# Two-layer trunk: window attention, gated convolution, routed mixture of experts

A Trainium2 kernel in Tile, and a series of changes to it. Each change is traced through the code, then its result is given.

Each of two layers runs `mixer`, which normalises `x`, projects it, computes windowed attention and a gated three-tap convolution and adds their output projection to `x`; `moe` then gathers tokens for 32 experts by one-hot matmuls and adds their results back. Many large fp32 matmul operands are split into a high and a low `F32R` part, so that two or three products on `T` keep the precision. Weights stream through 42 slots of tag "t4", short-lived rows through 6 slots of tag "t2", and matmul results through eight PSUM banks: two each for tags "A", "B" and "C", one each for "D" and "F". Semaphores follow from the traced reads and writes of each tile, and `pin` holds chosen engines to program order. In the mixer's projection loop `step` interleaves projections, attention units and work that `pend` postpones until `flush`.

## The inputs

The reference program's inputs, by name, type and shape:

~~~text
x: float32 [1, 512, 1024]
norm_mix: float32 [2, 1024]
w_in: float32 [2, 1024, 2304]
attn_sink: float32 [2, 8]
conv_w: float32 [2, 3, 512]
norm_attn_out: float32 [2, 512]
norm_conv_out: float32 [2, 512]
w_out: float32 [2, 1024, 1024]
norm_ffn: float32 [2, 1024]
w_router_group: float32 [2, 1024, 4]
b_router_group: float32 [2, 4]
w_router_expert: float32 [2, 1024, 32]
b_router_expert: float32 [2, 32]
w_expert_gate: float32 [2, 32, 1024, 512]
w_expert_up: float32 [2, 32, 1024, 512]
w_expert_down: float32 [2, 32, 512, 1024]
norm_final: float32 [1024]
~~~

## The kernel

This version passes the check below. Parts that the changes do not touch are left out, as marked.

~~~python
from contextlib import ExitStack
import numpy as np
import concourse.bass as bass
import concourse.tile as tile
from concourse import mybir
from concourse._compat import with_exitstack
F32 = mybir.dt.float32
F32R = mybir.dt.float32r
BF16 = mybir.dt.bfloat16
I32 = mybir.dt.int32
AF = mybir.ActivationFunctionType
OP = mybir.AluOpType
AX = mybir.AxisListType
P = 128
D = 1024
S = 512
NT = S // P
ND = D // P
DEPTH = 2
H = 8
HD = 64
E = 32
G = 4
EG = 8
DE = 512
NEG = -1e30
EPS = 1e-6
ROPE = 16
HALF = 8
FAR = 65536.0
PAIRS = [r + HALF if r < HALF else r - HALF if r < ROPE else r for r in range(32)]
STATIC = 4
BLOCKS = [
# ... lines 34 to 48 left out
NBLK = len(BLOCKS)
RANK, BASE, SLOTS, OFF, FIRST = [], [], [], [], []
for _b, _blk in enumerate(BLOCKS):
# ... lines 52 to 59 left out
    assert _o == P
assert sorted(RANK) == list(range(E)) and min(SLOTS) == 32 and RANK[:STATIC] == list(range(STATIC))
GROUPS = [(0, 1), (2,), (3, 4), (5, 6), (7, 8), (9, 10), (11, 12), (13,)]
GROUP_OF = {b: j for j, g in enumerate(GROUPS) for b in g}
WHOLE = 3
SUMS = {3: [0], 4: [1, 2], 5: [3, 4]}
MAXB = 32
NROW = 3 + 2 * E
def tiles_of(off, n):
    out = []
    while n:
        w = 128 if n >= 128 else 64 if n >= 64 else 32
        out.append((off, w))
        off, n = off + w, n - w
    return out
# ... lines 75 to 80 left out
C_N = _n
M_N = 2 * S + 3 * P
def shape_constants():
    c = np.zeros((P, C_N), np.float32)
    def put(name, v):
        a, b = _cols[name]
        c[:len(v), a:b] = v
# ... lines 88 to 110 left out
    pos = np.arange(S, dtype=np.float32)
    inv = np.float32(500000.0) ** (-np.arange(0, ROPE, 2, dtype=np.float32) / np.float32(ROPE))
    ang = pos[:, None] * inv[None, :].astype(np.float32)
    cos, sin = np.cos(ang).astype(np.float32), np.sin(ang).astype(np.float32)
    m[:, :S] = 1.0
    for b in (0, HD):
        for d in range(HALF):
            for r, sign in ((b + d, -1.0), (b + d + HALF, 1.0)):
                m[r, :S] = cos[:, d]
                m[r, S:2 * S] = sign * sin[:, d]
    qi, kj = np.arange(P)[:, None], np.arange(3 * P)[None, :]
    m[:, 2 * S:2 * S + 3 * P] = np.where(np.abs(kj - P - qi) <= P, 0.0, NEG)
    return np.concatenate([c, m], axis=1)
OSPLIT = [(kh, n, kk) for kh in (1, 0) for n in range(2) for kk in range(2)]
STEP = "P P K P S s T0 e T1 t1 n P R t0 w P P V v P P"
LATE = 1
PIN_MOE = NBLK
PINNED = "TG"
HEAD = ("T00 T01 T02 T03 T10 H00 T11 H01 T12 w0 H02 T13 H03 P00 T20 T30 H10 T21 T31 H11 T22 T32 H12 T23 T33 H13 w1 "
        "P01 c0 c1 c2 c3 P10 P11")
HEAD1 = ("f0 f1 f2 w0 T00 T10 H00 T01 T11 H01 f3 T02 T12 H02 T03 T13 H03 w1 P00 T20 T30 H10 T21 T31 H11 P10 "
         "T22 T32 H12 T23 T33 H13 c0 c1 c2 c3 P01 P11")
TURNS = ["BBCCDFBB", "BBBBCCBB"]
AHEAD = [2, 3]
BANKS = [["DF", "AA", "CC", "DF"], ["DF", "AA", "BB", "CC"]]
R_ATT, R_CNV, R_W, R_F, R_L = 0, 4, 8, 20, 28
N4 = 42
N2 = 6
KEEP_MIX, KEEP_OUT, KEEP_ROUTE, KEEP_FIRST, KEEP_SECOND, KEEP_PARTS, KEEP_LATE, KEEP_MOE = 28, 27, 5, 6, 8, 18, 20, 15
class Engine:
    def __init__(self, tc, engine):
        self.tc, self.engine, self.pinned = tc, engine, False
    def __getattr__(self, name):
        fn = getattr(self.engine, name)
        return (lambda *args, **kw: self.tc.keep_in_program_order(fn(*args, **kw))) if self.pinned else fn
@with_exitstack
def trunk(ctx, tc, x_d, norm_mix, w_in, attn_sink, conv_w, norm_attn_out, norm_conv_out, w_out,
          norm_ffn, w_rg, b_rg, w_re, b_re, w_gate, w_up, w_down, norm_final, consts, out, overflow=True):
    nc = tc.nc
    V, A, T, GP = (Engine(tc, e) for e in (nc.vector, nc.scalar, nc.tensor, nc.gpsimd))
    ctx.enter_context(tc.manual_schedule(engines={mybir.EngineType.SP}))
    fix = ctx.enter_context(tc.tile_pool(name="fix", bufs=1))
    t4p = ctx.enter_context(tc.tile_pool(name="t4", bufs=N4))
    t2p = ctx.enter_context(tc.tile_pool(name="t2", bufs=N2))
    smp = ctx.enter_context(tc.tile_pool(name="sm", bufs=1))
    psp = ctx.enter_context(tc.tile_pool(name="ps", bufs=2, space=bass.MemoryType.PSUM))
    def t4(shape, dt=F32):
        return t4p.tile(list(shape), dt, name="t4", tag="t4")
    def t2(shape, dt=F32):
        return t2p.tile(list(shape), dt, name="t2", tag="t2")
    def ps(tag, shape=(P, 512)):
        return psp.tile(list(shape), F32, name=tag, tag=tag, bufs=1 if tag in "DF" else 2)
    def small(name, shape, dt=F32, bufs=1):
        return smp.tile(list(shape), dt, name=name, tag=name, bufs=bufs)
    def f(ap):
        return ap.bitcast(F32)
    todo = []
    live = {}
    mem = {"held": 0, "keep": KEEP_MIX, "routed": -1, "experts": False}
    expert_of = {}
    def rows(w, n):
        return w.rearrange("(k p) c -> p k c", p=P)
    def load(key, shape, src, gate=-1):
        todo.append((key, shape, src, gate))
    FT = [("k", 4), ("v", 5), (("q", 0), 0)]
# ... lines 176 to 179 left out
    for l in range(DEPTH):
# ... lines 181 to 190 left out
        for blk in range(NBLK):
# ... lines 192 to 195 left out
            for kq, nm, w, o in part:
                load((nm, l, o, kq), (P, 2, DE), (w, l, o, kq * 256, kq * 256 + 256), l if o >= STATIC else -1)
            for kq in range(4):
                for o in os:
                    load(("d", l, o, kq), (P, D), (w_down, l, o, kq * P, kq * P + P), l if o >= STATIC else -1)
    load(("gz",), (P, D), norm_final[None, :].broadcast_to([P, D]))
    todo.reverse()
    def expert(l, o):
        if (l, o) not in expert_of:
            expert_of[l, o] = nc.values_load(
                perm[l][o:o + 1, 0:1], engines=[mybir.EngineType.SP], min_val=0, max_val=E - 1,
                skip_runtime_bounds_check_because="a permutation of the experts' numbers")
        return expert_of[l, o]
    perm = {}
    def room(key):
        return max(mem["keep"], KEEP_MIX) if key[0] in ("in", "rope", "mask", "out") and mem["experts"] else mem["keep"]
    def pump(most=10 ** 6):
        while most and todo and mem["held"] < N4 - room(todo[-1][0]) and todo[-1][3] <= mem["routed"]:
            key, shape, src, _ = todo.pop()
            if isinstance(src, tuple):
                w, l, o, k0, k1 = src
                if o < STATIC:
                    src = w[l, o][k0:k1]
                else:
                    src = w[l][bass.ds(expert(l, o), 1), k0:k1, :].rearrange("o p f -> (o p) f")
                if len(shape) == 3:
                    src = src.rearrange("(p i) c -> p i c", i=2)
            t = t4(shape)
            nc.sync.dma_start(t[:, S:S + 3 * P] if key[0] == "mask" else t, src)
            live[key] = t
            mem["held"] += 1
            most -= 1
    def keep(n):
        mem["keep"] = n
        pump()
    def done(key):
        del live[key]
        mem["held"] -= 1
        pump()
    x = fix.tile([P, NT, D], F32, name="x")
    cst = fix.tile([P, C_N], F32, name="cst")
    nmix = DEPTH * ND
    npar = nmix + DEPTH * R_L
    par = t2([npar, P])
    sink = fix.tile([P, DEPTH, H], F32, name="sink")
    rb = fix.tile([P, DEPTH, G + E], F32, name="rb")
    wr = fix.tile([P, DEPTH, ND, G + E], F32, name="wr")
    def load_x(t):
        nc.sync.dma_start(x[:, t], x_d[0, t * P:(t + 1) * P, :])
    load_x(0)
    nc.sync.dma_start(cst[:, :P], consts[:, :P])
    nc.sync.dma_start(par[:nmix, :], norm_mix.rearrange("l (r p) -> (l r) p", p=P))
    load_x(1)
    pump(1)
    for t in range(2, NT):
        load_x(t)
    pump(5)
    nc.sync.dma_start(cst[:, P:], consts[:, P:C_N])
    gf = fix.tile([P, DEPTH, ND], F32, name="gf")
    for l in range(DEPTH):
        nc.sync.dma_start(gf[:, l].rearrange("p (c i) -> p c i", i=2), norm_ffn[l].rearrange("(c p i) -> p c i", p=P, i=2))
        b = nmix + l * R_L
        for src, o, n in ((norm_attn_out, R_ATT, 4), (norm_conv_out, R_CNV, 4), (norm_ffn, R_F, ND)):
            nc.sync.dma_start(par[b + o:b + o + n, :], src[l].rearrange("(r p) -> r p", p=P))
        nc.sync.dma_start(par[b + R_W:b + R_W + 12, :], conv_w[l].rearrange("t (r p) -> (t r) p", p=P))
    nc.sync.dma_start(sink, attn_sink[None].broadcast_to([P, DEPTH, H]))
    pump(6)
    nc.sync.dma_start(rb[:, :, :G], b_rg[None].broadcast_to([P, DEPTH, G]))
    nc.sync.dma_start(rb[:, :, G:], b_re[None].broadcast_to([P, DEPTH, E]))
    for l in range(DEPTH):
        nc.sync.dma_start(wr[:, l, :, :G], w_rg[l].rearrange("(k p) e -> p k e", p=P))
        nc.sync.dma_start(wr[:, l, :, G:], w_re[l].rearrange("(k p) e -> p k e", p=P))
    pump()
    def C(name):
        a, b = _cols[name]
        return cst[:, a:b]
    ident, iota = C("id"), C("iota")
    gx = fix.tile([P, DEPTH, ND], F32, name="gx")
    onesf = fix.tile([P, 1], F32, name="onesf")
    V.memset(onesf, 1.0 / 512)
    mhalf = fix.tile([P, 4], F32, name="mhalf")
    V.memset(mhalf, -0.5)
    onesb = fix.tile([P, P], BF16, name="onesb")
    V.memset(onesb, 1.0)
    manyb = fix.tile([P, E], BF16, name="manyb")
    V.memset(manyb, float(E))
    trib = fix.tile([P, P], BF16, name="trib")
    prm = fix.tile([P, npar], F32, name="prm")
    tr = fix.tile([P, NT, 2], F32, name="tr")
    def pin(*engines):
        for e in (V, A, T, GP):
            e.pinned = e in engines
    def late_parameters():
        was = [e for e in (V, A, T, GP) if e.pinned]
        pin(V, T)
        V.tensor_copy(trib, C("tri"))
        V.tensor_copy(tr[:, :, 0], C("tok"))
        pp = ps("F", (P, P))
        T.transpose(pp[:, :npar], par, ident[:npar, :npar])
        V.tensor_copy(prm, pp[:, :npar])
        pin(*was)
    def mixer_norms():
        pp = ps("F", (P, P))
        T.transpose(pp[:, :nmix], par[:nmix], ident[:nmix, :nmix])
        V.tensor_copy(gx.rearrange("p l k -> p (l k)"), pp[:, :nmix])
    def router_weights():
        for l in range(DEPTH):
            was = [e for e in (V, A, T, GP) if e.pinned]
            pin(V, *was)
            V.tensor_tensor(wr[:, l], wr[:, l], prm[:, nmix + l * R_L + R_F:nmix + l * R_L + R_F + ND, None].to_broadcast([P, ND, G + E]),
                            op=OP.mult)
            pin(*was)
    def transpose4(dst, srcs):
        for n, s in enumerate(srcs):
            T.transpose(dst[:, n * P:(n + 1) * P], s, ident)
    def rstd_of(mean, o, engine=GP):
        engine.tensor_scalar(o, mean, EPS, None, op0=OP.add)
        GP.tensor_tensor(o, o, mhalf[:, :o.shape[1]], op=OP.pow)
        return o
    def row_rstd(t, o=None):
        ss = small("ss", [P, 1], bufs=4)
        junk = t2([P, D], BF16)
        A.activation(junk, x[:, t], AF.Square, scale=D ** -0.5, accum_out=ss)
        return rstd_of(ss, small("rstd", [P, 1], bufs=8) if o is None else o)
    def halves_rstd(p):
        ss = small("ssh", [P, 2], bufs=4)
        for n in range(2):
            A.activation(t2([P, 512], BF16), p[n], AF.Square, scale=D ** -0.5, accum_out=ss[:, n:n + 1])
        o = small("rstd", [P, 1], bufs=8)
        GP.tensor_scalar(o, ss[:, 0:1], ss[:, 1:2], EPS, op0=OP.add, op1=OP.add)
        GP.tensor_tensor(o, o, mhalf[:, 0:1], op=OP.pow)
        return o
    def split(src, scale, hi, lo, engine=V):
        if scale is None:
            A.activation(hi, src, AF.Copy)
            engine.tensor_sub(lo, src, f(hi))
        else:
            A.activation(hi, src, AF.Copy, scale=scale)
            V.scalar_tensor_tensor(lo, src, scale, f(hi), op0=OP.mult, op1=OP.subtract)
    def chunk(t, k):
        c = k // 2
        return x[:, t, c * 256:(c + 1) * 256].rearrange("p (q i) -> p i q", i=2)[:, k % 2]
    wsp = {}
    def wsplit(l, n):
        hi, lo = t4([P, ND, P], F32R), t4([P, ND, P], F32R)
        split(live["in", l, n], None, hi, lo, GP if n < 2 and n + l else V)
        wsp[n] = (hi, lo)
        done(("in", l, n))
    def mixer(l, before):
        b0 = nmix + l * R_L
        g_att, g_cnv = prm[:, b0 + R_ATT:b0 + R_ATT + 4], prm[:, b0 + R_CNV:b0 + R_CNV + 4]
        cw = prm[:, b0 + R_W:b0 + R_W + 12].rearrange("p (t c) -> p t c", t=3)
        hhi, hlo = ([t4([P, 2, S], F32R) for _ in range(ND // 2)] for _ in range(2))
        pin(V, A, T)
        def proj(n, p, k0, k1, s=slice(0, S)):
            hi, lo = wsp[n]
            for k in range(k0, k1):
                a, b = hhi[k // 2][:, k % 2, s], hlo[k // 2][:, k % 2, s]
                T.matmul(p[:, s], hi[:, k], a, start=k == 0, stop=False)
                T.matmul(p[:, s], hi[:, k], b, start=False, stop=False)
                T.matmul(p[:, s], lo[:, k], a, start=False, stop=k == ND - 1)
        pp, hp = {}, {}
        rsv = small("rsv", [P, 3, NT])
        tags = list(TURNS[l])
        def stage(what, a, b):
            if what == "f":
                p = before(a)
                if p:
                    A.activation(x[:, a, :512], p[0], AF.Copy)
                    V.tensor_copy(x[:, a, 512:], p[1])
            elif what == "T":
                key = a // 2, b
                if key not in hp:
                    hp[key] = ps(tags.pop(0), (P, 2, 2 * P))
                for i in range(2):
                    T.transpose(hp[key][:, i, a % 2 * P:(a % 2 + 1) * P], x[:, a, (2 * b + i) * P:(2 * b + i + 1) * P], ident)
            elif what == "H":
                p, s = hp.pop((a, b)), slice(a * 2 * P, (a + 1) * 2 * P)
                for i in range(2):
                    split(p[:, i], gx[:, l, 2 * b + i:2 * b + i + 1], hhi[b][:, i, s], hlo[b][:, i, s])
            elif what == "w":
                wsplit(l, a)
            elif what == "P":
                if a not in pp:
                    pp[a] = ps("A")
                proj(a, pp[a], 0, ND, slice(b * 256, b * 256 + 256))
            else:
                A.activation(t2([P, D], BF16), x[:, a], AF.Square, scale=D ** -0.5, accum_out=rsv[:, 0, a:a + 1])
                if a == NT - 1:
                    rstd_of(rsv[:, 0], rsv[:, 1])
                    GP.tensor_mul(rsv[:, 2], rsv[:, 1], rsv[:, 1])
        if l == 0:
            mixer_norms()
        for what in (HEAD, HEAD1)[l].split():
            stage(what[0], int(what[1]), int((what + "0")[2]))
        pin()
        rope, mask = live["rope", l], live["mask", l][:, S:S + 3 * P]
        sq_row = live["mask", l][:, :S]
        cos, sin = rope[:, 0], rope[:, 1]
        st, q = {}, {}
        k2, kl = (t4([P, 2, S], F32R) for _ in range(2))
        v2 = t4([P, NT, 2, 2, HD], F32R)
        yc = [t4([P, 2, S]) for _ in range(2)]
        ya = [t4([P, 2, S]) for _ in range(2)]
        SM, PT, Y = {}, {}, {}
        def half(n):
            return slice(n * HD, (n + 1) * HD)
        pend = []
        def flush():
            while pend:
                pend.pop(0)()
        def normed():
            w = ps("C")
            for t in range(NT):
                T.matmul(w[:, t * P:(t + 1) * P], rsv[:, 1, t:t + 1].to_broadcast([P, P]), ident, start=t == 0,
                         stop=t == NT - 1, skip_group_check=True)
            V.tensor_mul(cos, cos, w)
            V.tensor_mul(sin, sin, w)
            A.activation(sq_row, w, AF.Square)
        pend.append(normed)
        def roped(p, scale, use):
            a, b = t2([P, S]), t2([P, S])
            A.activation(a, p, AF.Copy, scale=scale)
            def rest():
                V.stream_shuffle(b, a, PAIRS)
                GP.tensor_mul(a, a, cos)
                V.tensor_mul(b, b, sin)
                V.tensor_add(a, a, b)
                use(a)
            pend.append(rest)
        def take_k(a):
            for g in range(2):
                r, o = half(g), half(1 - g)
                A.activation(k2[r, g], a[r], AF.Copy)
                V.tensor_sub(kl[r, g], a[r], f(k2[r, g]))
                GP.tensor_copy(k2[o, g], f(k2[r, g]))
                GP.tensor_copy(kl[o, g], f(kl[r, g]))
        def take_q(j, a):
            q[j] = t4([P, 2, S], F32R)
            for hf in range(2):
                r, o = half(hf), half(1 - hf)
                A.activation(q[j][r, hf], a[r], AF.Copy)
                V.tensor_sub(q[j][o, hf], a[r], f(q[j][r, hf]))
        def take_v(a):
            w = ps("A")
            transpose4(w, [a[:, t * P:(t + 1) * P] for t in range(NT)])
            w = w.rearrange("p (t g c) -> p t g c", t=NT, g=2)
            for t in range(NT):
                split(w[:, t], rsv[:, 1, t:t + 1], v2[:, t, :, 0], v2[:, t, :, 1])
        def take(what, p):
            if what == "k":
                roped(p, 1.0, take_k)
            elif what == "v":
                a = t2([P, S])
                A.activation(a, p, AF.Copy)
                pend.append(lambda: take_v(a))
            elif what[0] == "q":
                roped(p, HD ** -0.5, lambda a: take_q(what[1], a))
            elif what[0] == "u":
                st["u"] = t2([P, S])
                V.tensor_mul(st["u"], p, sq_row)
            elif what[0] == "c":
                cu = t4([P, S + 2])
                GP.memset(cu[:, 0:1], 0.0)
                GP.memset(cu[:, S + 1:S + 2], 0.0)
                c, v = what[1], st["u"]
                V.tensor_mul(cu[:, 1:S + 1], p, v)
                A.activation(v, cu[:, 1:S + 1], AF.Copy, scale=cw[:, 1, c:c + 1])
                V.scalar_tensor_tensor(v, cu[:, 0:S], cw[:, 0, c:c + 1], v, op0=OP.mult, op1=OP.add)
                V.scalar_tensor_tensor(v, cu[:, 2:S + 2], cw[:, 2, c:c + 1], v, op0=OP.mult, op1=OP.add)
            else:
                c = what[1]
                V.tensor_mul(yc[c // 2][:, c % 2], p, st["u"])
                sums("c", c, yc[c // 2][:, c % 2])
        ssp = ps("F", (P, 2, NT))
        sqs = t4([P, 2, S])
        def sums(kind, c, y):
            n = 0 if kind == "c" else 1
            if c == 0:
                A.activation(sqs[:, n], y, AF.Square)
                return
            sq = t2([P, S])
            A.activation(sq, y, AF.Square)
            GP.tensor_add(sqs[:, n], sqs[:, n], sq)
            if c < 3:
                return
            def rest():
                for t in range(NT):
                    T.matmul(ssp[:, n, t:t + 1], sqs[:, n, t * P:(t + 1) * P], onesf, start=n == 0 and t == 0,
                             stop=True, skip_group_check=True)
            pend.append(rest)
        def half_rstd(n):
            if n not in rr_of:
                flush()
                o = small("rr", [P, NT], bufs=2)
                if n:
                    rstd_of(ssp[:, n], o, V)
                else:
                    V.tensor_mul(o, ssp[:, n], rsv[:, 2])
                    rstd_of(o, o, V)
                    V.tensor_mul(o, o, rsv[:, 1])
                rr_of[n] = o
            return rr_of[n]
        def span(i):
            return max(i - 1, 0), min(i + 1, NT - 1)
        def scores(u):
            j, i = u
            k0, k1 = span(i)
            w = (k1 - k0 + 1) * P
            nb = small("nb", [P, 4, 2], bufs=3)
            sm = t4([P, 2, 3 * P])
            sp = []
            for hf in range(2):
                s = ps("C")
                g, qs, ks = j // 2, slice(i * P, (i + 1) * P), slice(k0 * P, (k1 + 1) * P)
                T.matmul(s[:, :w], q[j][:, hf, qs], k2[:, g, ks], start=True, stop=False)
                T.matmul(s[:, :w], q[j][:, hf, qs], kl[:, g, ks], start=False, stop=True)
                sp.append(s)
            SM[u] = (sm, nb, sp)
        def greatest(u):
            j, i = u
            k0, k1 = span(i)
            w, m0 = (k1 - k0 + 1) * P, (k0 - i + 1) * P
            sm, nb, sp = SM[u]
            for hf in range(2):
                h = 2 * j + hf
                V.tensor_tensor_reduce(sm[:, hf, :w], sp[hf][:, :w], mask[:, m0:m0 + w], 1.0,
                                       sink[:, l, h:h + 1], OP.add, OP.max, nb[:, 0, hf:hf + 1])
            V.tensor_scalar(nb[:, 1], nb[:, 0], -1.0, None, op0=OP.mult)
            V.tensor_add(nb[:, 3], sink[:, l, 2 * j:2 * j + 2], nb[:, 1])
        def exps(u):
            k0, k1 = span(u[1])
            w = (k1 - k0 + 1) * P
            sm, nb, _ = SM[u]
            for hf in range(2):
                A.activation(sm[:, hf, :w], sm[:, hf, :w], AF.Exp, bias=nb[:, 1, hf:hf + 1],
                             accum_out=nb[:, 2, hf:hf + 1])
            A.activation(nb[:, 3], nb[:, 3], AF.Exp)
        def normalise(u):
            k0, k1 = span(u[1])
            w = (k1 - k0 + 1) * P
            sm, nb, _ = SM[u]
            V.tensor_add(nb[:, 2], nb[:, 2], nb[:, 3])
            V.reciprocal(nb[:, 2], nb[:, 2])
            for hf in range(2):
                V.tensor_scalar(sm[:, hf, :w], sm[:, hf, :w], nb[:, 2, hf:hf + 1], None, op0=OP.mult)
        def turn(u, hf):
            k0, k1 = span(u[1])
            n = k1 - k0 + 1
            if hf == 0:
                PT[u] = t4([P, 2, 3 * P], F32R), t4([P, 2, 3 * P], F32R), {}
            w = PT[u][2][hf] = ps("B")
            transpose4(w, [SM[u][0][:, hf, b * P:(b + 1) * P] for b in range(n)])
        def turned(u, hf):
            k0, k1 = span(u[1])
            n = k1 - k0 + 1
            split(PT[u][2][hf][:, :n * P], None, *(m[:, hf, :n * P] for m in PT[u][:2]))
            if hf:
                del SM[u]
        def values(u):
            j, i = u
            k0, k1 = span(i)
            hi, lo, _ = PT.pop(u)
            y, g = ps("D", (P, 2, P)), j // 2
            Y[u] = y
            for b in range(k1 - k0 + 1):
                c = slice(b * P, (b + 1) * P)
                T.matmul(y, v2[:, k0 + b, g].rearrange("p a c -> p (a c)"), hi[:, :, c], start=b == 0, stop=False,
                         skip_group_check=True)
                T.matmul(y[:HD], v2[:, k0 + b, g, 0], lo[:, :, c], start=False, stop=b == k1 - k0, skip_group_check=True)
        def valued(u):
            j, i = u
            y, s = Y.pop(u), slice(i * P, (i + 1) * P)
            yl = small("yl", [P, P])
            for hf in range(2):
                A.activation(yl[half(hf)], y[HD:, hf], AF.Copy)
                V.tensor_add(ya[j // 2][half(hf), j % 2, s], y[:HD, hf], yl[half(hf)])
            if i == NT - 1:
                sums("a", j, ya[j // 2][:, j % 2])
                del q[j]
        units = {}
        for j in range(4):
            for i in range(NT):
                units[4 + 4 * j + i] = (j, i)
        def step(n, parts, ahead, before):
            a, b = units.get(n), units.get(n - 1)
            for what in STEP.split():
                m = what[0]
                if m == "P":
                    parts.pop(0)()
                elif m == "K":
                    before()
                elif m == "R" and n != 1:
                    flush()
                elif m == "w":
                    ahead()
                elif m in "Ssen" and a:
                    {"S": scores, "s": greatest, "e": exps, "n": normalise}[m](a)
                elif m in "Tt" and b:
                    {"T": turn, "t": turned}[m](b, int(what[1]))
                elif m in "Vv" and b:
                    {"V": values, "v": valued}[m](b)
        wo, rr_of, yhi, ylo = {}, {}, {}, {}
        def ysplit(kh, c):
            n = c // 2
            if c % 2 == 0:
                yhi[kh, n], ylo[kh, n] = (t4([P, 2, S], F32R) for _ in range(2))
            y, g = ((ya, g_att), (yc, g_cnv))[kh]
            split(y[n][:, c % 2], g[:, c:c + 1], yhi[kh, n][:, c % 2], ylo[kh, n][:, c % 2])
        def osplit(kh, n, kk):
            hi, lo = t4([P, 2, S], F32R), t4([P, 2, S], F32R)
            split(live["out", l, kh, n, kk], None, hi, lo, GP)
            wo[kh, n, kk] = (hi, lo)
            done(("out", l, kh, n, kk))
        nf = len(FT)
        PINS = [dict(T=T, V=V, A=A, G=GP)[c] for c in PINNED]
        pin(*PINS)
        def last():
            pass
        for n in range(nf):
            p = pp[n] if n in pp else ps("A")
            def ahead():
                if n + 2 < nf:
                    pin(*(PINS if n >= 2 else [V, A, T]))
                    wsplit(l, n + 2)
                    pin(*PINS)
                else:
                    osplit(*OSPLIT[n + 2 - nf])
                if l == 0 and n == 2:
                    late_parameters()
                if l == 0 and n == 10:
                    router_weights()
            def part(k):
                if n not in pp:
                    proj(n, p, k, k + 1)
                if n == nf - 1 and k > 4:
                    ysplit(1, k - 5)
            step(n, [lambda k=k: part(k) for k in range(ND)], ahead, last)
            def last(n=n, p=p):
                take(FT[n][0], p)
                del wsp[n]
# ... lines 637 to 640 left out
        def out_part(kh, n, t, rr):
            p = ps("A")
            s = slice(t * P, (t + 1) * P)
            def part(k0, k1):
                for k in range(k0, k1):
                    hi, lo = wo[kh, n, k // 2]
                    yh, yl = (m[kh, k // 2][:, k % 2, s] for m in (yhi, ylo))
                    T.matmul(p, yh, hi[:, k % 2], start=k == 0, stop=False)
                    T.matmul(p, yh, lo[:, k % 2], start=False, stop=False)
                    T.matmul(p, yl, hi[:, k % 2], start=False, stop=k == 3)
                if k1 == 4:
                    xs = x[:, t, n * 512:(n + 1) * 512]
                    V.scalar_tensor_tensor(xs, p, rr()[:, t:t + 1], xs, op0=OP.mult, op1=OP.add)
            return part
        def out_group(*a):
            out_part(*a)(0, 4)
        groups = [(1, n, t) for n in range(2) for t in range(NT)]
        for n in range(nf, nf + 4):
            parts = []
            for _ in range(2):
                part = out_part(*groups.pop(0), lambda: half_rstd(0))
                parts += [lambda k=k, part=part: part(k, k + 1) for k in range(4)]
            step(n, parts, lambda: osplit(*OSPLIT[n + 2 - nf]), lambda: ysplit(0, n - nf) if n < nf + 3 else None)
        done(("mask", l))
        pin()
        ysplit(0, 3)
        def ra():
            return half_rstd(1)
# ... lines 669 to 672 left out
        for t in range(e):
            out_group(0, 0, t, ra)
            if t:
# ... lines 676 to 680 left out
                rt.ranks(t - 1)
                for kh in range(2 if t - 1 < e - 2 else 0):
                    rt.gather(t - 1, kh)
            out_group(0, 1, t, ra)
            rt.mean(t)
        pin(T, A, GP)
        part = out_part(0, 0, e, ra)
        part(0, 2)
# ... lines 689 to 691 left out
        part(2, 4)
        pin(T, A, GP, V)
        for kh in range(2):
            rt.logits(e - 1, kh)
# ... lines 696 to 713 left out
        rt.ranks(e)
        counts(rt.st)
        rt.gather(e - 1, 1)
        for kh in range(2):
            rt.gather(e, kh)
        return rt.st
    def router(l):
        L = small("L", [P, NT, G + E])
# ... lines 722 to 734 left out
        class rt:
            def mean(t, n=None):
                if n is None:
                    row_rstd(t, tr[:, t, 1:2])
                    return
                junk = t2([P, 512], BF16)
                A.activation(junk, x[:, t, n * 512:(n + 1) * 512], AF.Square, scale=D ** -0.5, accum_out=ss2[:, n:n + 1])
                if n:
                    o = tr[:, t, 1:2]
                    GP.tensor_scalar(o, ss2[:, 0:1], ss2[:, 1:2], EPS, op0=OP.add, op1=OP.add)
                    GP.tensor_tensor(o, o, mhalf[:, 0:1], op=OP.pow)
            def turn(t, kh):
                p = ps("B")
                transpose4(p, [x[:, t, (kh * 4 + k) * P:(kh * 4 + k + 1) * P] for k in range(4)])
                xp[t, kh] = p
            def taken(t, kh, engine=A):
                xt[t, kh] = t2([P, 4, P])
                p = xp.pop((t, kh)).rearrange("p (k t) -> p k t", k=4)
                if engine is A:
                    A.activation(xt[t, kh], p, AF.Copy)
                else:
                    V.tensor_copy(xt[t, kh], p)
            def logits(t, kh):
                if not lg:
                    lg.append(ps("C", (P, NT, G + E)))
                w = xt.pop((t, kh))
                for k in range(4):
                    T.matmul(lg[0][:, t], w[:, k], wr[:, l, kh * 4 + k], start=t == 0 and kh == 0 and k == 0,
                             stop=kh == 1 and k == 3, skip_group_check=True)
            def choose(t):
                V.scalar_tensor_tensor(L[:, t], lg[0][:, t], tr[:, t, 1:2], rb[:, l], op0=OP.mult, op1=OP.add)
                w = small("w4", [P, 2, G], bufs=2)
                V.tensor_reduce(v[:, 0, t:t + 1], L[:, t, :G], axis=AX.X, op=OP.max)
                V.scalar_tensor_tensor(w[:, 0], L[:, t, :G], v[:, 0, t:t + 1], rev, op0=OP.is_ge, op1=OP.mult)
                V.tensor_reduce(v[:, 3, t:t + 1], w[:, 0], axis=AX.X, op=OP.max)
                V.tensor_scalar(w[:, 1], rev, v[:, 3, t:t + 1], 1.0, op0=OP.is_equal, op1=OP.subtract)
                V.scalar_tensor_tensor(me[:, t].rearrange("p (g e) -> p g e", g=G),
                                       w[:, 1, :, None].to_broadcast([P, G, EG]), -NEG,
                                       L[:, t, G:].rearrange("p (g e) -> p g e", g=G), op0=OP.mult, op1=OP.add)
                V.max(m8[:, t], me[:, t])
                V.max_index(i8[:, t], m8[:, t], me[:, t])
                V.tensor_scalar(oh1[:, t], io32, i8[:, t, 0:1], None, op0=OP.is_equal)
                V.scalar_tensor_tensor(ab[:, t], io32, i8[:, t, 1:2], oh1[:, t], op0=OP.is_equal, op1=OP.add)
            def ranks(t):
                V.tensor_scalar(far[:, t], ab[:, t, :n0], -FAR, FAR, op0=OP.mult, op1=OP.add)
                for u in range(t):
                    T.matmul(rk[:, t], onesb, ab[:, u], start=u == 0, stop=False)
                T.matmul(rk[:, t], trib, ab[:, t], start=t == 0, stop=True)
                for e in range(n0):
                    V.tensor_scalar(oh[:, t, OFF[e]:OFF[e] + SLOTS[e]], iota[:, :SLOTS[e]], rk[:, t, e:e + 1],
                                    far[:, t, e:e + 1], op0=OP.subtract, op1=OP.is_equal)
                V.tensor_scalar(oh2[:, t], io32, i8[:, t, 1:2], None, op0=OP.is_equal)
            def gather(t, kh):
                if t == 0:
                    pg[kh] = ps("FC"[kh], (P, 4, P))
                for k in range(4):
                    T.matmul(pg[kh][:, k], chunk(t, kh * 4 + k), oh[:, t], start=t == 0 and k == 0,
                             stop=t == NT - 1, skip_group_check=True)
            st = dict(ranks=ranks, gather=gather, pg=pg, L=L, v=v, oh1=oh1, oh2=oh2, wk=wk, me=me, ge=ge, rks=rks, gt=gt, ab=ab, m8=m8, oh=oh, rk=rk)
        return rt
    def counts(q):
        ab = q["ab"]
        a0 = _cols["rank"][0]
        p = ps("B", (P, 4 + E))
        kc, kr = p[:, :4], p[:, 4:]
        T.matmul(kc[:E, 0:1], ident[:E, :E], cst[:E, a0 + 1:a0 + 2], start=True, stop=False)
        for t in range(NT):
            T.matmul(kc[:E, 0:1], ab[:, t], manyb[:, 0:1], start=False, stop=t == NT - 1)
        T.matmul(kr[:E], C("first")[:E], C("force")[:E], start=True, stop=False)
        for t in range(NT):
            T.matmul(kr[:E], manyb, ab[:, t], start=False, stop=t == NT - 1)
        q.update(kc=kc, kr=kr)
# ... lines 807 to 844 left out
        def col(n):
            return v[:, n, :]
# ... lines 847 to 885 left out
        def col(n):
            return v[:, n, :]
# ... lines 888 to 912 left out
        def col(n):
            return v[:, n, :]
# ... lines 915 to 994 left out
    def moe(l, before):
# ... lines 996 to 998 left out
        def onehot(j):
            b, w = GROUPS[j][0], len(GROUPS[j]) * P
            sq = small("sq", [P, 2, NT], bufs=2)
            GP.tensor_scalar(sq, q["v"][:, 16:18, :], -float(b * P), None, op0=OP.add)
            oh = t4([P, NT, 2 * P], F32R)
            io = iota[:, :w]
            for t in range(NT):
                V.tensor_scalar(oh[:, t, :w], io, sq[:, 0, t:t + 1], None, op0=OP.is_equal)
                V.scalar_tensor_tensor(oh[:, t, :w], io, sq[:, 1, t:t + 1], f(oh[:, t, :w]), op0=OP.is_equal, op1=OP.add)
            ohq[j] = oh
        def gather1(b, c0, c1):
            if c0 == 0:
                hg[b] = t4([P, ND, P])
            j = GROUP_OF[b]
            s = (b - GROUPS[j][0]) * P
            for c in range(c0, c1, 2):
                p = ps("B", (P, 2, P))
                for cc in range(2):
                    for t in range(NT):
                        T.matmul(p[:, cc], chunk(t, c + cc), f(ohq[j][:, t, s:s + P]), start=t == 0, stop=t == NT - 1)
                for cc in range(2):
                    A.activation(hg[b][:, c + cc], p[:, cc], AF.Copy, scale=g_ffn[:, c + cc:c + cc + 1])
        def parts(t):
            xt = x[:, t].rearrange("p (c q i) -> p c i q", c=4, i=2)
            hi, lo = t4([P, 4, 2, P], F32R), t4([P, 4, 2, P], F32R)
            A.activation(hi, xt, AF.Copy)
            V.tensor_sub(lo, xt, f(hi))
            q["xs"][t] = [m.rearrange("p c i q -> p (c i) q") for m in (hi, lo)]
        def gather(j, c):
            b, w = GROUPS[j][0], len(GROUPS[j]) * P
            if c % 4 == 0:
                hg.setdefault(b, []).append(t4([P, 4, 2 * P]))
            p = ps("B", (P, 2, 2 * P))
            for cc in range(2):
                for t in range(NT):
                    for i in range(2):
                        T.matmul(p[:, cc, :w], q["xs"][t][i][:, c + cc], ohq[j][:, t, :w], start=t == 0 and i == 0,
                                 stop=t == NT - 1 and i == 1)
            for cc in range(2):
                A.activation(hg[b][c // 4][:, c % 4 + cc, :w], p[:, cc, :w], AF.Copy, scale=g_ffn[:, c + cc:c + cc + 1])
        def hidden(b, k):
            if b < WHOLE:
                return hg[b][:, k]
            b0 = GROUPS[GROUP_OF[b]][0]
            return hg[b0][k // 4][:, k % 4, (b - b0) * P:(b - b0 + 1) * P]
        def table():
            tab = st["tab"] = t2([P, NT, NROW], F32R)
            V.tensor_copy(tab[:, :, 0:2], tr)
            V.tensor_sub(tab[:, :, 2], tr[:, :, 1], f(tab[:, :, 1]))
            V.tensor_copy(tab[:, :, 3:3 + E], st["gt"])
            V.tensor_sub(tab[:, :, 3 + E:], st["gt"], f(tab[:, :, 3:3 + E]))
        def rows_of(j):
            w = len(GROUPS[j]) * P
            p = ps("B", (P, 2 * P))
            for t in range(NT):
                T.matmul(p[:NROW, :w], st["tab"][:, t], ohq[j][:, t, :w], start=t == 0, stop=t == NT - 1)
            st["rows"] = t2([NROW, 2 * P])
            A.activation(st["rows"][:, :w], p[:NROW, :w], AF.Copy)
        def slots(j):
            m = len(GROUPS[j])
            p = ps("B", (P, 2, 2 + E))
            for n in range(m):
                T.matmul(p[:, n], st["rows"][:, n * P:(n + 1) * P], C("sel")[:NROW], start=True, stop=True)
            g = small("tg", [P, 2, 3], bufs=4)
            V.tensor_copy(g[:, :m, :2], p[:, :m, :2])
            for n, b in enumerate(GROUPS[j]):
                tg[b] = g[:, n]
                for o in range(FIRST[b], FIRST[b] + len(BLOCKS[b])):
                    for s, w in tiles_of(OFF[o], SLOTS[o]):
                        V.tensor_copy(g[s:s + w, n, 2:3], p[s:s + w, n, 2 + o:3 + o])
# ... lines 1069 to 1112 left out
        def combine(b, t, tags="DF"):
            yhi, ylo, gm = yy[b]
            for n in range(2):
                s = slice(n * 512, (n + 1) * 512)
                p = ps(tags[n])
                T.matmul(p, gm[:, t * P:(t + 1) * P], yhi[:, s], start=True, stop=False)
                T.matmul(p, gm[:, t * P:(t + 1) * P], ylo[:, s], start=False, stop=True)
                V.tensor_add(x[:, t, s], x[:, t, s], p)
        sums = {}
        def begin(t):
            sums[t] = [ps(tag) for tag in BANKS[l][t]]
            for n in range(2):
                T.matmul(sums[t][n], ident, x[:, t, n * 512:(n + 1) * 512], start=True, stop=False)
        def finish(t):
            yhi, ylo, gm = yy[NBLK - 1]
            if t not in sums:
                begin(t)
            for n in range(2):
                s = slice(n * 512, (n + 1) * 512)
                T.matmul(sums[t][n], gm[:, t * P:(t + 1) * P], yhi[:, s], start=False, stop=False)
                T.matmul(sums[t][n], gm[:, t * P:(t + 1) * P], ylo[:, s], start=False, stop=True)
            return sums[t]
# ... lines 1135 to 1141 left out
        def rest():
            route(l, q)
            onehot(0)
            st["gt"] = gates(q)
            table()
        def first():
            gather1(1, 0, 2)
            rows_of(0)
            gather1(1, 2, 4)
            slots(0)
        def both(*what):
            return lambda: [fn() for fn in what]
        def all_parts():
            mem["keep"] = KEEP_PARTS
            for t in range(NT):
                parts(t)
# ... lines 1158 to 1201 left out
    def nothing(t):
        pass
# ... lines 1204 to 1219 left out
_INS = ["x", "norm_mix", "w_in", "attn_sink", "conv_w", "norm_attn_out", "norm_conv_out", "w_out", "norm_ffn",
        "w_router_group", "b_router_group", "w_router_expert", "b_router_expert", "w_expert_gate", "w_expert_up",
        "w_expert_down", "norm_final"]
_OUTS = [((1, S, D), "float32")]
def build(shapes, **kw):
    import concourse.bacc as _bacc
    nc = _bacc.Bacc("TRN2", target_bir_lowering=False, num_devices=1)
    args = []
    for name in _INS + ["consts"]:
        args.append(nc.dram_tensor(f"in_{name}_dram", shapes[f"in_{name}_dram"], F32, kind="ExternalInput").ap())
    for i, (shape, dtype) in enumerate(_OUTS):
        args.append(nc.dram_tensor(f"out_{i}_dram", shape, mybir.dt.from_np(np.dtype(dtype)), kind="ExternalOutput").ap())
    with tile.TileContext(nc, schedule_with_timeline_sim=True) as tc:
        trunk(tc, *args, **kw)
    return nc
def kernel(**inputs):
    from concourse.bass_utils import run_bass_kernel_spmd as _run
    arrays = {f"in_{name}_dram": np.ascontiguousarray(inputs[name]) for name in _INS}
    arrays["in_consts_dram"] = shape_constants()
    nc = build({k: a.shape for k, a in arrays.items()})
    res = _run(nc, [arrays], core_ids=[0])
    return res.results[0]["out_0_dram"]
~~~

## The check

Each version is built for the chip and then run in the instruction-level simulator with its race detector on. The run must end, and the outputs must be finite and agree with the reference within bounds. A version can fail by a data race (a PSUM bank conflict among them), a semaphore race, a deadlock, NaN or inf, wrong values, a read of memory that it has not written, or a refusal by the build. The simulator fills memory that was never written with NaN and refuses most reads of bytes that still belong to an earlier tile. Tile gives a tile its slot at its first write; tiles of one tag take their slots in the order in which the code first writes them, while other ready work may be reordered; a deadlock over slots is found when the kernel is built.

## Change 1, to the kernel above

~~~diff
--- before.py
+++ after.py
@@ -338,11 +338,11 @@
     wsp = {}
     def wsplit(l, n):
         hi, lo = t4([P, ND, P], F32R), t4([P, ND, P], F32R)
-        split(live["in", l, n], None, hi, lo, GP if n < 2 and n + l else V)
+        split(live["in", l, n], None, hi, lo, GP if n < 2 else V)
         wsp[n] = (hi, lo)
         done(("in", l, n))
     def mixer(l, before):
-        b0 = nmix + l * R_L
+        b0 = l * R_L
         g_att, g_cnv = prm[:, b0 + R_ATT:b0 + R_ATT + 4], prm[:, b0 + R_CNV:b0 + R_CNV + 4]
         cw = prm[:, b0 + R_W:b0 + R_W + 12].rearrange("p (t c) -> p t c", t=3)
         hhi, hlo = ([t4([P, 2, S], F32R) for _ in range(ND // 2)] for _ in range(2))
~~~

The change runs the low-part subtraction of layer 0's first `wsplit` on `GP` instead of `V`, and drops `nmix` from `b0` in `mixer`. Two things are to be checked: whether the `GP` subtraction in `split` reads `hi` only after `A` has written it, and whether the columns of `prm` that `g_att`, `g_cnv` and `cw` take from `b0` hold the parameters of those names.

`wsplit` calls `split` with a `scale` of `None`, so `A.activation(hi, src, AF.Copy)` writes `hi`, and `engine.tensor_sub(lo, src, f(hi))` reads the same tile through a bitcast. Only `n` = 0 in layer 0 moves to `GP`. The operands are `t4` tiles in SBUF, which `GP` can reach, and the traced read of `hi` after its write becomes a semaphore wait. This place holds.

`late_parameters` copies the transpose of `par` into `prm`, so column r holds row r of `par`. Rows 0 to 15 are `norm_mix`, since `nmix` is 16; the loads with `b = nmix + l * R_L` start at row 16.

In layer 0 `b0` is now 0. `g_att` is columns 0:4 and `g_cnv` columns 4:8, all `norm_mix`; `cw` is columns 8:20, eight of layer 1's `norm_mix` and four of `norm_attn_out`. In layer 1 `b0` is 28, so `g_att` and `g_cnv` take taps 1 and 2 of layer 0's `conv_w`, and `cw` takes layer 0's `norm_ffn` and four columns of layer 1's `norm_attn_out`. Every column is written, so the outputs are finite but scaled by the wrong parameters.

Verdict: it gives wrong values.

Result: the version gave wrong values.

~~~text
output 0 (1, 512, 1024): relative error 1.272e+00 (under 2e-2 is asked for); farthest at (0, 127, 713): -9.824957847595215 for 7.596582412719727
~~~

## Change 2, to the kernel above

~~~diff
--- before.py
+++ after.py
@@ -126,10 +126,10 @@
 LATE = 1
 PIN_MOE = NBLK
 PINNED = "TG"
-HEAD = ("T00 T01 T02 T03 T10 H00 T11 H01 T12 w0 H02 T13 H03 P00 T20 T30 H10 T21 T31 H11 T22 T32 H12 T23 T33 H13 w1 "
-        "P01 c0 c1 c2 c3 P10 P11")
+HEAD = ("z40 T00 T01 T02 T03 z08 T10 H00 T11 H01 T12 w0 H02 T13 H03 w1 z16 P00 T20 T30 H10 T21 T31 H11 T22 T32 H12 T23 T33 "
+        "H13 P01 P10 P11")
 HEAD1 = ("f0 f1 f2 w0 T00 T10 H00 T01 T11 H01 f3 T02 T12 H02 T03 T13 H03 w1 P00 T20 T30 H10 T21 T31 H11 P10 "
-         "T22 T32 H12 T23 T33 H13 c0 c1 c2 c3 P01 P11")
+         "T22 T32 H12 T23 T33 H13 P01 P11")
 TURNS = ["BBCCDFBB", "BBBBCCBB"]
 AHEAD = [2, 3]
 BANKS = [["DF", "AA", "CC", "DF"], ["DF", "AA", "BB", "CC"]]
@@ -232,6 +232,7 @@
         del live[key]
         mem["held"] -= 1
         pump()
+    fix.tile([P, 32], F32, name="gap")
     x = fix.tile([P, NT, D], F32, name="x")
     cst = fix.tile([P, C_N], F32, name="cst")
     nmix = DEPTH * ND
@@ -277,6 +278,7 @@
     V.memset(mhalf, -0.5)
     onesb = fix.tile([P, P], BF16, name="onesb")
     V.memset(onesb, 1.0)
+    A.activation(small("ss", [P, 1], bufs=4), onesf, AF.Copy)
     manyb = fix.tile([P, E], BF16, name="manyb")
     V.memset(manyb, float(E))
     trib = fix.tile([P, P], BF16, name="trib")
@@ -371,8 +373,11 @@
                     T.transpose(hp[key][:, i, a % 2 * P:(a % 2 + 1) * P], x[:, a, (2 * b + i) * P:(2 * b + i + 1) * P], ident)
             elif what == "H":
                 p, s = hp.pop((a, b)), slice(a * 2 * P, (a + 1) * 2 * P)
+                g = [gx[:, l, 2 * b + i:2 * b + i + 1] for i in range(2)]
                 for i in range(2):
-                    split(p[:, i], gx[:, l, 2 * b + i:2 * b + i + 1], hhi[b][:, i, s], hlo[b][:, i, s])
+                    A.activation(hhi[b][:, i, s], p[:, i], AF.Copy, scale=g[i])
+                for i in range(2):
+                    V.scalar_tensor_tensor(hlo[b][:, i, s], p[:, i], g[i], f(hhi[b][:, i, s]), op0=OP.mult, op1=OP.subtract)
             elif what == "w":
                 wsplit(l, a)
             elif what == "P":
@@ -380,14 +385,19 @@
                     pp[a] = ps("A")
                 proj(a, pp[a], 0, ND, slice(b * 256, b * 256 + 256))
             else:
-                A.activation(t2([P, D], BF16), x[:, a], AF.Square, scale=D ** -0.5, accum_out=rsv[:, 0, a:a + 1])
-                if a == NT - 1:
-                    rstd_of(rsv[:, 0], rsv[:, 1])
-                    GP.tensor_mul(rsv[:, 2], rsv[:, 1], rsv[:, 1])
-        if l == 0:
-            mixer_norms()
+                z = ps("B", (P, P))
+                for _ in range(10 * a + b):
+                    T.matmul(z, onesb, onesb, start=True, stop=True)
+        def squares():
+            junk = t2([P, D], BF16)
+            for t in range(NT):
+                A.activation(junk, x[:, t], AF.Square, scale=D ** -0.5, accum_out=rsv[:, 0, t:t + 1])
+            rstd_of(rsv[:, 0], rsv[:, 1])
+            GP.tensor_mul(rsv[:, 2], rsv[:, 1], rsv[:, 1])
         for what in (HEAD, HEAD1)[l].split():
             stage(what[0], int(what[1]), int((what + "0")[2]))
+            if l == 0 and what == "z40":
+                mixer_norms()
         pin()
         rope, mask = live["rope", l], live["mask", l][:, S:S + 3 * P]
         sq_row = live["mask", l][:, :S]
@@ -453,7 +463,8 @@
                 roped(p, HD ** -0.5, lambda a: take_q(what[1], a))
             elif what[0] == "u":
                 st["u"] = t2([P, S])
-                V.tensor_mul(st["u"], p, sq_row)
+                A.activation(st["u"], p, AF.Copy)
+                GP.tensor_mul(st["u"], st["u"], sq_row)
             elif what[0] == "c":
                 cu = t4([P, S + 2])
                 GP.memset(cu[:, 0:1], 0.0)
@@ -585,8 +596,10 @@
                     parts.pop(0)()
                 elif m == "K":
                     before()
-                elif m == "R" and n != 1:
+                elif m == "R" and n > 2:
                     flush()
+                elif m == "R" and n == 1:
+                    squares()
                 elif m == "w":
                     ahead()
                 elif m in "Ssen" and a:
@@ -595,6 +608,8 @@
                     {"T": turn, "t": turned}[m](b, int(what[1]))
                 elif m in "Vv" and b:
                     {"V": values, "v": valued}[m](b)
+            if n == 2:
+                flush()
         wo, rr_of, yhi, ylo = {}, {}, {}, {}
         def ysplit(kh, c):
             n = c // 2
~~~

The change adds unread matmuls into a `z` tile of tag "B" to `HEAD`, moves the squares into `squares` with one `junk` tile, and shifts the early flushes. Two things are to be checked: whether every `z` gets its "B" slot from releases that need nothing later in `T`'s program order, and whether `squares` fills `rsv` before `normed` and `take_v` read it.

`ps` gives tag "B" two buffers. In layer 0 `z40` writes its `z` with 40 matmuls and takes one. `TURNS[0]` begins "BBCC", so `T00` gives `hp[0, 0]` the other, and `T01` gives `hp[0, 1]` the first again once those 40 matmuls end. `T02` and `T03` use "C". `z08` then needs a third "B" while both are held.

`hp[0, 0]` is released after `H00` reads all of `p[:, i]`, whose second 128 columns `T10` writes. `hp[0, 1]` needs `T11` and `H01` in the same way. `HEAD` places `T10` and `T11` after `z08`, and `pin(V, A, T)` keeps `T` in program order. So `z08` waits for `H00` or `H01`, these wait for `T10` and `T11`, and both transposes wait behind `z08` on `T`. The circle is closed with two slots held and none coming free.

`squares` is traced at `R` of step 1, and `normed` and `take_v` run in the flush that ends step 2, so the order around `rsv` is right. The build stops at the "B" slot all the same.

Verdict: it deadlocks.

Result: the version deadlocked.

~~~text
DeadlockException: Deadlock detected!
Tile jc_11486 (needed by I-11487, InstMemset from kernel.py::931) is waiting for a slot of tag 'jc' (without tag= or offset=, a tile's tag is its name) of pool 'sm' (bufs=1); all of that tag's slots are held by jc_5706.
Tile B_211 (needed by I-212, InstMatmult from kernel.py::145) is waiting for a slot of tag 'B' (without tag= or offset=, a tile's tag is its name) of pool 'ps' (bufs=2); all of that tag's slots are held by B_199, B_202.
If the tiles on a line above must be live at the same time, raise bufs= for their tag or give some of them another tag.
  line 1254, in kernel: nc = build({k: a.shape for k, a in arrays.items()})
  line 1247, in build: with tile.TileContext(nc, schedule_with_timeline_sim=True) as tc:
~~~

## Change 3, to the kernel above

~~~diff
--- before.py
+++ after.py
@@ -126,10 +126,10 @@
 LATE = 1
 PIN_MOE = NBLK
 PINNED = "TG"
-HEAD = ("T00 T01 T02 T03 T10 H00 T11 H01 T12 w0 H02 T13 H03 P00 T20 T30 H10 T21 T31 H11 T22 T32 H12 T23 T33 H13 w1 "
-        "P01 c0 c1 c2 c3 P10 P11")
+HEAD = ("z40 T00 T01 T02 T03 z08 T10 H00 T11 H01 T12 w0 H02 T13 H03 w1 z16 P00 T20 T30 H10 T21 T31 H11 T22 T32 H12 T23 T33 "
+        "H13 P01 P10 P11")
 HEAD1 = ("f0 f1 f2 w0 T00 T10 H00 T01 T11 H01 f3 T02 T12 H02 T03 T13 H03 w1 P00 T20 T30 H10 T21 T31 H11 P10 "
-         "T22 T32 H12 T23 T33 H13 c0 c1 c2 c3 P01 P11")
+         "T22 T32 H12 T23 T33 H13 P01 P11")
 TURNS = ["BBCCDFBB", "BBBBCCBB"]
 AHEAD = [2, 3]
 BANKS = [["DF", "AA", "CC", "DF"], ["DF", "AA", "BB", "CC"]]
@@ -232,6 +232,7 @@
         del live[key]
         mem["held"] -= 1
         pump()
+    fix.tile([P, 32], F32, name="gap")
     x = fix.tile([P, NT, D], F32, name="x")
     cst = fix.tile([P, C_N], F32, name="cst")
     nmix = DEPTH * ND
@@ -277,6 +278,7 @@
     V.memset(mhalf, -0.5)
     onesb = fix.tile([P, P], BF16, name="onesb")
     V.memset(onesb, 1.0)
+    A.activation(small("ss", [P, 1], bufs=4), onesf, AF.Copy)
     manyb = fix.tile([P, E], BF16, name="manyb")
     V.memset(manyb, float(E))
     trib = fix.tile([P, P], BF16, name="trib")
@@ -371,8 +373,11 @@
                     T.transpose(hp[key][:, i, a % 2 * P:(a % 2 + 1) * P], x[:, a, (2 * b + i) * P:(2 * b + i + 1) * P], ident)
             elif what == "H":
                 p, s = hp.pop((a, b)), slice(a * 2 * P, (a + 1) * 2 * P)
+                g = [gx[:, l, 2 * b + i:2 * b + i + 1] for i in range(2)]
                 for i in range(2):
-                    split(p[:, i], gx[:, l, 2 * b + i:2 * b + i + 1], hhi[b][:, i, s], hlo[b][:, i, s])
+                    A.activation(hhi[b][:, i, s], p[:, i], AF.Copy, scale=g[i])
+                for i in range(2):
+                    V.scalar_tensor_tensor(hlo[b][:, i, s], p[:, i], g[i], f(hhi[b][:, i, s]), op0=OP.mult, op1=OP.subtract)
             elif what == "w":
                 wsplit(l, a)
             elif what == "P":
@@ -380,14 +385,18 @@
                     pp[a] = ps("A")
                 proj(a, pp[a], 0, ND, slice(b * 256, b * 256 + 256))
             else:
-                A.activation(t2([P, D], BF16), x[:, a], AF.Square, scale=D ** -0.5, accum_out=rsv[:, 0, a:a + 1])
-                if a == NT - 1:
-                    rstd_of(rsv[:, 0], rsv[:, 1])
-                    GP.tensor_mul(rsv[:, 2], rsv[:, 1], rsv[:, 1])
-        if l == 0:
-            mixer_norms()
+                z = ps("D", (P, P))
+                for _ in range(10 * a + b):
+                    T.matmul(z, onesb, onesb, start=True, stop=True)
+        def squares():
+            for t in range(NT):
+                A.activation(t2([P, D], BF16), x[:, t], AF.Square, scale=D ** -0.5, accum_out=rsv[:, 0, t:t + 1])
+            rstd_of(rsv[:, 0], rsv[:, 1])
+            GP.tensor_mul(rsv[:, 2], rsv[:, 1], rsv[:, 1])
         for what in (HEAD, HEAD1)[l].split():
             stage(what[0], int(what[1]), int((what + "0")[2]))
+            if l == 0 and what == "z40":
+                mixer_norms()
         pin()
         rope, mask = live["rope", l], live["mask", l][:, S:S + 3 * P]
         sq_row = live["mask", l][:, :S]
@@ -453,7 +462,8 @@
                 roped(p, HD ** -0.5, lambda a: take_q(what[1], a))
             elif what[0] == "u":
                 st["u"] = t2([P, S])
-                V.tensor_mul(st["u"], p, sq_row)
+                A.activation(st["u"], p, AF.Copy)
+                GP.tensor_mul(st["u"], st["u"], sq_row)
             elif what[0] == "c":
                 cu = t4([P, S + 2])
                 GP.memset(cu[:, 0:1], 0.0)
@@ -585,8 +595,10 @@
                     parts.pop(0)()
                 elif m == "K":
                     before()
-                elif m == "R" and n != 1:
+                elif m == "R" and n > 2:
                     flush()
+                elif m == "R" and n == 1:
+                    squares()
                 elif m == "w":
                     ahead()
                 elif m in "Ssen" and a:
@@ -595,6 +607,8 @@
                     {"T": turn, "t": turned}[m](b, int(what[1]))
                 elif m in "Vv" and b:
                     {"V": values, "v": valued}[m](b)
+            if n == 2:
+                flush()
         wo, rr_of, yhi, ylo = {}, {}, {}, {}
         def ysplit(kh, c):
             n = c // 2
~~~

The change adds unread matmuls into a `z` tile of tag "D" to `HEAD`, moves the squares from the head into `squares` at step 1, and flushes at the end of step 2. Two things are to be checked: whether `rsv`, `cos`, `sin` and `sq_row` are final before their readers, and whether each `z` and the `hp` tile of tag "D" can take its single buffer in turn.

`R` calls `squares` at step 1: four activations fill `rsv[:, 0]`, `rstd_of` writes `rsv[:, 1]`, and `GP.tensor_mul` writes `rsv[:, 2]`. `R` flushes only for `n > 2`, so the first flush ends step 2. It pops `normed` first, which reads `rsv[:, 1]` and rewrites `cos`, `sin` and `sq_row`; then come the `rest` of "k" and `take_v`. The `rest` of `("q", 0)` is flushed in step 3, before `units[4]` scores. "u" is not among the three printed entries of `FT`, and the fourth entry is taken at `K` of step 4. Every reader is traced after its writer and waits for it.

`ps` gives "D" one buffer. Its first writes in the head are `z40`, `z08`, `z16`, then `hp[1, 0]` at `T20`, because `TURNS[0][4]` is "D". Each `z` is touched only by its 40, 8 or 16 matmuls, which precede the next user on the pinned `T`, so its release needs nothing later. `T20` and `T30` write all 512 columns, and `H10` frees them. `values` asks for "D" from step 5 on, and `HEAD1` has no `z`.

Verdict: it passes the check.

Result: the version passed the check.

## Change 4, on top of change 3

~~~diff
--- before.py
+++ after.py
@@ -389,8 +389,9 @@
                 for _ in range(10 * a + b):
                     T.matmul(z, onesb, onesb, start=True, stop=True)
         def squares():
+            junk = t2([P, D], BF16)
             for t in range(NT):
-                A.activation(t2([P, D], BF16), x[:, t], AF.Square, scale=D ** -0.5, accum_out=rsv[:, 0, t:t + 1])
+                A.activation(junk, x[:, t], AF.Square, scale=D ** -0.5, accum_out=rsv[:, 0, t:t + 1])
             rstd_of(rsv[:, 0], rsv[:, 1])
             GP.tensor_mul(rsv[:, 2], rsv[:, 1], rsv[:, 1])
         for what in (HEAD, HEAD1)[l].split():
~~~

The change makes the four activations in `squares` write their elementwise output to one shared `junk` tile instead of a fresh `t2` tile each. Two things are to be checked: whether successive writes to `junk` are ordered with each `accum_out` still landing in its own column of `rsv`, and whether the `t2` slots can still be granted in code order with `junk` held across all four.

All four activations in `squares` now write `junk` on `A`, and each overwrites the one before. The tracked write-after-write dependency keeps them in code order, and no line reads `junk`. Each sum goes to `rsv[:, 0, t:t + 1]`, a column that only pass `t` writes. The Trainium skill, "ScalarE activation tables: per-element evaluation and per-set limits", says that the accumulator output adds the fp32 results, so the BF16 `junk` plays no part in it. `rstd_of` reads the four columns afterwards.

`t2` has `N2 = 6` slots. `junk` is first written at `R` of step 1, after the `a` of "k" at `K`. In the printed lines the tiles read later still are `par`, which `late_parameters` reads in step 2 of layer 0, and that `a`, which the flush ending step 2 reads. `junk` makes three. Its release needs only the fourth activation, which waits for `x` and for nothing later in the code.

The `a` of "v" at `K` of step 2 and the `b` of "k" in the flush bring the count to five even with `junk` and `par` still held. Each slot is granted in code order.

Verdict: it passes the check.

Result: the version passed the check.
